# A change to a kernel

A Trainium2 kernel in raw Bass. Each change is traced through the code before it is run; then its result is given, and at the end why.

## The inputs

From the reference program:

~~~python
D_MODEL = 1024
BATCH = 1
SEQ = 256
DEPTH = 2
N_A = DEPTH // 2
PLE_DIM = 256
NORM_EPS = 1e-6
L2_EPS = 1e-6
GDN_QK_HEADS = 8
GDN_V_HEADS = 16
GDN_HEAD_DIM = 128
GDN_CONV = 4
GDN_CHUNK = 64
GDN_QK_W = GDN_QK_HEADS * GDN_HEAD_DIM
GDN_V_W = GDN_V_HEADS * GDN_HEAD_DIM
GDN_CONV_W = 2 * GDN_QK_W + GDN_V_W
GDN_IN_W = GDN_CONV_W + GDN_V_W + 2 * GDN_V_HEADS
NSA_HEADS = 16
NSA_GROUPS = 4
NSA_HEAD_DIM = 64
NSA_REP = NSA_HEADS // NSA_GROUPS
CMP_BLOCK = 32
CMP_STRIDE = 16
CMP_HIDDEN = 256
SEL_BLOCK = 64
SEL_TOPK = 16
WINDOW = 512
Q_BLOCK = 128
FORCED_SCORE = 1e4
NSA_Q_W = NSA_HEADS * NSA_HEAD_DIM
NSA_QG_W = NSA_Q_W + 3 * NSA_HEADS
NSA_KV_W = 6 * NSA_GROUPS * NSA_HEAD_DIM
FFN_HIDDEN = ((8 * D_MODEL + 3 * 256 - 1) // (3 * 256)) * 256
kernel_name = "yoco_gdn_nsa_hybrid"
_drawn_inputs = setup_inputs
def setup_inputs(seed: int = 0) -> dict:
    key = jax.random.key(seed)
    ks = jax.random.split(key, 24)
    f32 = jnp.float32
    n_b = DEPTH - N_A
    def nrm(k, shape, fan_in):
        return jax.random.normal(k, shape, f32) * (fan_in ** -0.5)
    def gain(k, shape):
        return 1.0 + 0.05 * jax.random.normal(k, shape, f32)
    dt = jnp.exp(jax.random.uniform(ks[10], (N_A, GDN_V_HEADS), f32, math.log(1e-3), math.log(1e-1)))
    return {
        "x": jax.random.normal(ks[0], (BATCH, SEQ, D_MODEL), f32),
        "p": jax.random.normal(ks[1], (DEPTH, BATCH, SEQ, PLE_DIM), f32),
        "mix_pre_norm": gain(ks[2], (DEPTH, D_MODEL)),
        "mix_post_norm": gain(ks[3], (DEPTH, D_MODEL)),
        "ffn_pre_norm": gain(ks[4], (DEPTH, D_MODEL)),
        "ffn_post_norm": gain(ks[5], (DEPTH, D_MODEL)),
        "gdn_w_in": nrm(ks[6], (N_A, D_MODEL, GDN_IN_W), D_MODEL),
        "gdn_conv_w": nrm(ks[7], (N_A, GDN_CONV, GDN_CONV_W), GDN_CONV),
        "gdn_a_log": jnp.log(jax.random.uniform(ks[8], (N_A, GDN_V_HEADS), f32, 1.0, 16.0)),
        "gdn_dt_bias": dt + jnp.log(-jnp.expm1(-dt)),
        "gdn_o_norm": gain(ks[9], (N_A, GDN_HEAD_DIM)),
        "gdn_w_out": nrm(ks[11], (N_A, GDN_V_W, D_MODEL), GDN_V_W),
        "kv_norm": gain(ks[12], (D_MODEL,)),
        "kv_w": nrm(ks[13], (D_MODEL, NSA_KV_W), D_MODEL),
        "cmp_pos": 0.1 * jax.random.normal(ks[14], (2, CMP_BLOCK, NSA_HEAD_DIM), f32),
        "cmp_w1": nrm(ks[15], (2, CMP_BLOCK * NSA_HEAD_DIM, CMP_HIDDEN), CMP_BLOCK * NSA_HEAD_DIM),
        "cmp_w2": nrm(ks[16], (2, CMP_HIDDEN, NSA_HEAD_DIM), CMP_HIDDEN),
        "nsa_w_qg": nrm(ks[17], (n_b, D_MODEL, NSA_QG_W), D_MODEL),
        "nsa_w_o": nrm(ks[18], (n_b, NSA_Q_W, D_MODEL), NSA_Q_W),
        "ffn_w_in": nrm(ks[19], (DEPTH, D_MODEL, 2 * FFN_HIDDEN), D_MODEL),
        "ffn_w_out": nrm(ks[20], (DEPTH, FFN_HIDDEN, D_MODEL), FFN_HIDDEN),
        "ple_w_in": nrm(ks[21], (DEPTH, PLE_DIM, D_MODEL), PLE_DIM),
        "ple_w_gate": nrm(ks[22], (DEPTH, D_MODEL, D_MODEL), D_MODEL),
    }
def setup_inputs(seed=0):
    import zlib
    import numpy as np
    out = dict(_drawn_inputs(seed))
    spreads = {}
    factors = {}
    for name, (base, spread) in spreads.items():
        noise = np.random.default_rng([zlib.crc32(name.encode()), seed]).standard_normal(out[name].shape)
        drawn = base * np.exp(spread * noise) if base else spread * noise
        out[name] = __import__('jax').numpy.asarray(drawn.astype(out[name].dtype))
    for name, factor in factors.items():
        out[name] = (out[name] * factor).astype(out[name].dtype)
    return out
~~~

## The kernel

This version passes the check below. Parts that the changes do not touch are left out, as marked.

~~~python
from contextlib import ExitStack
import concourse.bass as bass
from concourse import mybir
P = 128
T = 256
TT = T // P
DM = 1024
KD = DM // P
HK, HV, HD = 8, 16, 128
CONVW = (2 * HK + HV) * HD
FFN = 2816
KF = FFN // P
# ... lines 13 to 16 left out
UW = 256
# ... lines 18 to 29 left out
STAGES = [("qkv", 8), ("z", 4), ("gout", 4), ("fin0", 11), ("fout0", 6), ("pin0", 1), ("gate0", 2),
          ("kv", 3), ("q", 2), ("wo", 2), ("fin1", 11), ("fout1", 6), ("pin1", 1), ("gate1", 2)]
PAIRS = {s[0]: s[1] for s in STAGES}
U0 = {}
_u = 0
for _n, _p in STAGES:
    U0[_n] = _u
# ... lines 37 to 41 left out
RING_OFF = 160
FLIPPED = ("gate0", "kv", "q", "wo", "fin1", "fout1", "pin1")
def place(stage, q):
    if stage.startswith("pin"):
        return 1 if stage in FLIPPED else 0
    return 1 - q if stage in FLIPPED else q
# ... lines 48 to 53 left out
def build(nc, x, p, mix_pre_norm, mix_post_norm, ffn_pre_norm, ffn_post_norm, gdn_w_in, gdn_conv_w, gdn_a_log,
          gdn_dt_bias, gdn_o_norm, gdn_w_out, kv_norm, kv_w, cmp_pos, cmp_w1, cmp_w2, nsa_w_qg, nsa_w_o,
          ffn_w_in, ffn_w_out, ple_w_in, ple_w_gate, out):
    with ExitStack() as ctx:
# ... lines 58 to 61 left out
        raw = sb("w_raw", [P, 2, 8 * UW])
        whi = sb("w_hi", [P, 2, 8 * UW], F32R)
        wlo = sb("w_lo", [P, 2, 8 * UW], F32R)
# ... lines 65 to 191 left out
                if len(shape) > 1 else v
        def over(ap, axis, n):
            shape = list(ap.shape)
            shape.insert(axis, n)
            return ap.unsqueeze(axis).to_broadcast(shape)
        def gain(col, k):
            return vecs[:, col + k:col + k + 1]
        MIXPRE, MIXPOST, FFNPRE, FFNPOST, KVN, ONORM, POS = (0, 8), (16, 24), (32, 40), (48, 56), 64, 72, 96
        landed = [sem("landed0"), sem("landed1")]
        ring = landed + [sem(f"ring{i}") for i in range(2, RING)]
        S = {}
        for name in ("wt_act wt_dve hi_done lo_done hi_first lo_first unit_done x_in x_in1 w_first vec0_in vec_in small_in gain_in "
                     "cst_pool cst_dve mixg_ps mixg_sb xn_act xn_dve xt_ps h_ready "
                     "h_sq sq_ready root_done rpost_done xhi_done xlo_done vec_ps vec_sb pre_root rcol_done rb_ps rpre_done "
                     "res_ps res_sb ss_b fin_ps tr_ps ht_ps g_ps ple_m kv_ps v_sb kv_sb q_sb tk_ps tk_sb ba_ps ba_dve ba_act "
                     "tap_done conv_dve conv_extra conv_done silu_done l2_sq sum_ps sum_sb sumt_ps l2_dve l2_root cum_ps cum_act cum_dve "
                     "gtri_done kq_ps dA_ps dA_ex dQ_ps dQ_ex eq_ps eq_ex a_sb qk_sb qdec_sb kt_ps ktok_sb vt_ps bv_sb w_init "
                     "y_ps y_sb t_ps t_sb ap_sb wp_sb zq_hi zq_lo hi_half wq_hi mk_dve p0_act mx0_dve z_ps w_upd u_ps vn_sb fv_sb s_ps s_sb ks_ps r1_sb o_ps o_sb o_sq on_dve on_root on_rec ot_sb "
                     "ot_ps ohi_done olo_done zs_sb "
                     "sg_done hid_done fhi_done flo_done pt_ps phi_done plo_done sgm_done "
                     "ablk_act ablk_dve pts_act w1_in hid_ps hb_sb hid_sb kc_ps kc_sb "
                     "gt_ps gt_dve gt_done cs_ps cs_dve cs_act pct_ps pct_sb fx_dve "
                     "sc_ps mx_dve p_act rl_dve pw_dve ptr_ps av_ps ahi alo out_st").split():
            S[name] = sem(name)
        def block_copies(copy, v, done):
            for par in range(2):
                for e in range(2):
                    src = ckv[64 * e:64 * e + 64, v].rearrange("p t (n c r) -> p c t n r", c=8, r=2)[:, :, :, :, par]
                    dst = ablk[64 * par:64 * par + 64, v, :, 0:60].rearrange("p c (t e n) -> p c t e n", t=2, e=2)
                    for half in range(2):
                        for t in range(2):
                            last = copy(dst[:, 8 * half:8 * half + 8, t, e, :], src[:, :, t, half:half + NC], *cargs(v))
                        last.then_inc(done, 1)
            copy(ablk[:, v, :, 60], vecs[:, POS + 16 * v:POS + 16 * v + 16], *cargs(v)).then_inc(done, 1)
        def cargs(v):
            return (ACT.Copy,) if v == 0 else ()
        def odd(ap, b):
            return ap.rearrange("p h (m e b) -> p h m e b", e=2, b=b)[:, :, :, 1, :]
        def even(ap, b):
            return ap.rearrange("p h (m e b) -> p h m e b", e=2, b=b)[:, :, :, 0, :]
        def o_low(head):
            j, n = divmod(head, 4)
            return 2 * j + n if n < 2 else HK + 2 * j + n - 2
        def ring_raw(u):
            s = u % RING
            return raw[:, s, :] if s < 2 else gdn[:, 2048 * (s - 2):2048 * (s - 1)]
        def ring_count(u):
            return 32 * (u // RING) + (16 if u % RING == 0 else 32)
        block = ctx.enter_context(nc.Block())
        win = gdn_w_in[0].rearrange("(k p) n -> p k n", p=P)
        wout = gdn_w_out[0].rearrange("(k p) n -> p k n", p=P)
        fin = [ffn_w_in[i].rearrange("(k p) (s n) -> p k s n", p=P, s=2) for i in range(2)]
        fout = [ffn_w_out[i].rearrange("(k p) n -> p k n", p=P) for i in range(2)]
        pin = [ple_w_in[i].rearrange("(k p) n -> p k n", p=P) for i in range(2)]
        pgt = [ple_w_gate[i].rearrange("(k p) n -> p k n", p=P) for i in range(2)]
        wkv = kv_w.rearrange("(k p) n -> p k n", p=P)
        wvv = kv_w.rearrange("(k p) (s n) -> p k s n", p=P, s=3)
        wqg = nsa_w_qg[0].rearrange("(k p) n -> p k n", p=P)
        wwo = nsa_w_o[0].rearrange("(k p) n -> p k n", p=P)
        def source(stage, i, q):
            cols = bass.ds(i * (2 * UW) + q * UW, UW)
            if stage == "qkv":
                return win[:, :, cols]
            return wqg[:, :, cols]
        def wide_source(stage, u):
            if stage == "z":
                return win[:, 4 * (u % 2):4 * (u % 2) + 4, CONVW + (u // 2) * NW:CONVW + (u // 2 + 1) * NW]
            if stage == "gout":
                return wout[:, 4 * (u % 4):4 * (u % 4) + 4, (u // 4) * NW:(u // 4 + 1) * NW]
            if stage[:4] == "fout":
                k = sum(FOUT_K[:u % 6])
                return fout[int(stage[4])][:, k:k + FOUT_K[u % 6], (u // 6) * NW:(u // 6 + 1) * NW]
            w = wwo if stage == "wo" else pgt[int(stage[4])]
# ... lines 265 to 268 left out
        def _(sp):
            def halves(q, dst, src, n):
                for e in range(2):
                    part = slice(0, n // 2) if e == 0 else slice(n // 2, n)
                    sp.dma_start(dst[:, part, :], src[:, part, :]).then_inc(landed[q], 16)
            def pairs(q, src):
                dst = raw[:, q, :].rearrange("p (k s n) -> p k s n", s=2, n=UW)
                for e in range(2):
                    sp.dma_start(dst[:, :, e, :], src[:, :, e, :]).then_inc(landed[q], 16)
            def load(stage, i, q):
                halves(q, raw[:, q, :].rearrange("p (k n) -> p k n", n=UW), source(stage, i, q), KD)
            def load_wide(stage, u):
                n = unit_width(stage, u)
                if stage.startswith("pin"):
                    halves(u, raw[:, u, 0:n].rearrange("p (k n) -> p k n", n=NW),
                           pin[int(stage[3])][:, u, :].rearrange("p (c n) -> p c n", n=NW), 2)
                    return
                halves(u % 2, raw[:, u % 2, 0:n].rearrange("p (k n) -> p k n", n=NW), wide_source(stage, u), n // NW)
            def load_fin(layer, i, q):
                pairs(q, fin[layer][:, 4 * q:4 * q + 4, :, bass.ds(i * UW, UW)])
            def load_kv(u):
# ... lines 290 to 292 left out
                halves(u % 2, raw[:, u % 2, :].rearrange("p (k n) -> p k n", n=UW), kv_source(u), KD)
            sp.dma_start(h[:, 0, :], x[0, 0:P, :]).then_inc(S["x_in"], 16)
            sp.dma_start(h[:, 1, :], x[0, P:T, :]).then_inc(S["x_in1"], 16)
            first = raw[:, 0, :].rearrange("p (k n) -> p k n", n=UW)
            sp.dma_start(first[:, 0:4, :], source("qkv", 0, 0)[:, 0:4, :]).then_inc(S["w_first"], 16)
            sp.dma_start(first[:, 4:8, :], source("qkv", 0, 0)[:, 4:8, :]).then_inc(landed[0], 16)
            for u in range(1, 2 * PAIRS["qkv"]):
                if u >= RING:
                    sp.wait_ge(S["lo_done"], u - RING + 1)
                dst, src = ring_raw(u).rearrange("p (k n) -> p k n", n=UW), source("qkv", u // 2, u % 2)
                for part in (slice(0, 4), slice(4, 8)):
                    sp.dma_start(dst[:, part, :], src[:, part, :]).then_inc(ring[u % RING], 16)
            def stream(stage):
                for u in range(2 * PAIRS[stage]):
                    sp.wait_ge(S["lo_done"], U0[stage] + u - 1)
                    load_wide(stage, u)
            def ffn_weights(layer):
                with sp.Fori(0, PAIRS["fin0"]) as i:
                    for q in range(2):
                        sp.wait_ge(S["lo_done"], i * 2 + (U0[f"fin{layer}"] + q - 1))
# ... lines 313 to 318 left out
            for u in range(6):
                sp.wait_ge(S["lo_done"], U0["kv"] + u - 1)
                load_kv(u)
            for i in range(PAIRS["q"]):
                for q in range(2):
                    sp.wait_ge(S["lo_done"], U0["q"] + 2 * i + q - 1)
                    load("q", i, q)
            stream("wo")
# ... lines 327 to 334 left out
        def _(pool):
            g = nc.gpsimd
            def small_transfers():
                pool.wait_ge(landed[0], 16)
                pool.wait_ge(landed[1], 32)
# ... lines 340 to 349 left out
                for n, row in ((0, mix_post_norm[0]), (1, ffn_post_norm[0])):
                    pool.dma_start(pgain[:, n, :], row.partition_broadcast(P)).then_inc(S["gain_in"], 16)
            n = [0]
            def sel(dst, src, op, fill, base, pattern, cm):
                if n[0]:
                    pool.wait_ge(S["cst_pool"], n[0])
                g.affine_select(out=dst, in_=src, compare_op=op, fill=fill, base=base, pattern=pattern,
                                channel_multiplier=cm).then_inc(S["cst_pool"], 1)
                n[0] += 1
            pool.wait_ge(S["cst_dve"], 2)
            sel(ident[:, :], ident[:, :], ALU.not_equal, 1.0, 0, [[-1, P]], 1)
            pool.wait_ge(S["cst_dve"], N_DCST)
            sel(tri_le[:, :], ones[:, :], ALU.is_ge, 0.0, 0, [[1, P]], -1)
            sel(tri_gt[:, :], ones[:, :], ALU.is_gt, 0.0, 0, [[-1, P]], 1)
            sel(identb[:, :], ident[:, :], ALU.is_ge, 0.0, 0, [[0, P]], 0)
            sel(causb[:, :], causb[:, :], ALU.is_ge, NEG, 0, [[-1, P]], 1)
            sel(cmask[:, :, :], cmask[:, :, :], ALU.is_ge, NEG, -31, [[P, TT], [-16, NC]], 1)
            for v in range(1, LV):
                b = 1 << v
                m = masks[:, v, :].rearrange("p (m b) -> p m b", b=b)
                sel(m, m, ALU.is_ge, 0.0, 0, [[-b, P // b], [0, b]], 1)
                sel(m, m, ALU.is_ge, 0.0, b - 1, [[b, P // b], [0, b]], -1)
            for base in (0, -P):
                sel(even0[:, :], even0[:, :], ALU.not_equal, 1.0, base, [[-1, P]], 2)
            sel(rmask[:, :], rmask[:, :], ALU.is_ge, 0.0, 0, [[-NC, NR]], 1)
            sel(rmask[:, :], rmask[:, :], ALU.is_ge, 0.0, NC - 1, [[NC, NR]], -1)
            assert n[0] == N_CST
            small_transfers()
            w1 = cmp_w1.rearrange("v (c p) n -> p v c n", p=P)
            for part in range(8):
                pool.wait_ge(S["unit_done"], U0["fin0"] + 2 * part + 2)
                pool.dma_start(pw1[:, part // 4, 4 * (part % 4):4 * (part % 4) + 4, :],
                               w1[:, part // 4, 4 * (part % 4):4 * (part % 4) + 4, :]).then_inc(S["w1_in"], 16)
# ... lines 383 to 388 stand in the diff
            def transpose(o, i):
                return nc.tensor.transpose(o, i, ident[:, :])
            def unit_products(q, b, xh, xl, tile, k, start, stop):
                o, col = bank(b, 2, T)[:, tile, :], k * UW + tile * P
                mm(o, whi[:, q, col:col + P], xh(k), start=start, stop=False, skip_group_check=True)
                mm(o, whi[:, q, col:col + P], xl(k), start=False, stop=False, skip_group_check=True)
                return mm(o, wlo[:, q, col:col + P], xh(k), start=False, stop=stop, skip_group_check=True)
            def stage_unit(name, q, xh, xl, i, b):
                pe.wait_ge(S["lo_done"], i * 2 + (U0[name] + q + 1))
                for tile in range(2):
                    for k in range(KD):
                        last = unit_products(place(name, q), b, xh, xl, tile, k, k == 0, k == KD - 1)
                last.then_inc(S["unit_done"], 1)
            def token_products(q, n, b, xs, a, kk, k0, first, end):
                hi, lo = xs(k0 + kk, a)
                o, w_h, w_l = bank(b, NW), whi[:, q, kk * NW:(kk + 1) * NW], wlo[:, q, kk * NW:(kk + 1) * NW]
                mm(o, hi, w_h, start=first and kk == 0, stop=False, skip_group_check=True)
                mm(o, hi, w_l, start=False, stop=False, skip_group_check=True)
                return mm(o, lo, w_h, start=False, stop=end and kk == n - 1, skip_group_check=True)
            def unit_by_k(q, n, banks, xs, k0, first, end, ready=None):
                for kk in range(n):
                    if ready:
                        ready(k0 + kk)
                    for a in range(TT):
                        last = token_products(q, n, banks[a], xs, a, kk, k0, first, end)
                last.then_inc(S["unit_done"], 1)
            def unit_by_token(q, n, banks, xs, k0, first, end, first_done=None, ready=None, between=None):
                for a in range(TT):
                    for kk in range(n):
                        if ready:
                            ready(k0 + kk, a)
                        last = token_products(q, n, banks[a], xs, a, kk, k0, first, end)
                    if a == 0:
# ... lines 422 to 425 left out
                last.then_inc(S["unit_done"], 1)
# ... lines 427 to 434 left out
            def token(a):
                return slice(a * P, (a + 1) * P)
# ... lines 437 to 450 left out
            def post_stage(name, ks, banks, xs, ready=None, after_first=None):
                per = len(ks)
                for c in range(2):
                    for u in range(per):
                        pe.wait_ge(S["lo_done"], U0[name] + c * per + u + 1)
                        k0 = sum(ks[:u])
                        if u < per - 1:
                            unit_by_k(place(name, u % 2), ks[u], banks[c], xs, k0, u == 0, False, ready if c == 0 else None)
                        else:
                            unit_by_token(place(name, u % 2), ks[u], banks[c], xs, k0, u == 0, True, "res_ps",
# ... lines 461 to 463 left out
            def logit_rows(c0, n, b, hi_k, lo_k):
                o, cols = ps[0:n, b, 0:T], slice(c0, c0 + n)
# ... lines 466 to 500 left out
            for k in range(KD):
# ... lines 502 to 504 left out
                if k == 4:
                    pe.wait_ge(S["lo_done"], 1)
                for tile in range(2):
                    last = unit_products(0, QKV_BANKS[0], x_hi, x_lo, tile, k, k == 0 and tile == 0, k == KD - 1)
            last.then_inc(S["unit_done"], 1)
# ... lines 510 to 541 left out
            def delta(j):
# ... lines 543 to 569 left out
                def y_products(v, c):
# ... lines 571 to 577 left out
                    for n in range(2):
                        pair = slice(2 * n, 2 * n + 2)
# ... lines 580 to 603 left out
                def z_part(part):
                    q, kk = divmod(part, 4)
                    if kk < 3:
                        pe.wait_ge(S["zq_lo"], 3 * (2 * j + q) + kk + 1)
                    else:
                        pe.wait_ge(S["lo_done"], U0["z"] + 2 * j + q + 1)
# ... lines 610 to 613 left out
                    if kk == 3:
                        last.then_inc(S["unit_done"], 1)
# ... lines 616 to 697 left out
            def ffn_and_ple(layer):
# ... lines 699 to 710 left out
                def block_(i, par, before=None):
                    banks = (2 * par, 2 * par + 1)
                    pe.wait_ge(S["lo_done"], i * 2 + (U0[fin_] + 1))
                    unit_by_k(place(fin_, 0), 4, banks, x_tok, 0, True, False)
                    if before:
                        before()
                    pe.wait_ge(S["lo_done"], i * 2 + (U0[fin_] + 2))
                    unit_by_token(place(fin_, 1), 4, banks, x_tok, 4, False, True, "fin_ps")
# ... lines 719 to 723 left out
                pe.wait_ge(S["lo_done"], U0[fin_] + 1)
                unit_by_token(place(fin_, 0), 4, (0, 1), x_tok, 0, True, False, None, first_operand)
                pe.wait_ge(S["lo_done"], U0[fin_] + 2)
                unit_by_token(place(fin_, 1), 4, (0, 1), x_tok, 4, False, True, "fin_ps",
# ... lines 728 to 746 left out
                for u in range(2):
                    pe.wait_ge(S["lo_done"], U0[pin_] + u + 1)
                    for c in range(2):
                        for a in range(TT):
                            o, s, col = bank(4 + 2 * c + a, NW), place(pin_, u), u * DM + c * NW
                            mm(o, phl[:, u, token(a)], whi[:, s, col:col + NW], start=u == 0, stop=False, skip_group_check=True)
                            mm(o, phl[:, u, token(a)], wlo[:, s, col:col + NW], start=False, stop=False, skip_group_check=True)
                            last = mm(o, phl[:, 2 + u, token(a)], whi[:, s, col:col + NW], start=False, stop=u == 1,
                                      skip_group_check=True)
                    last.then_inc(S["unit_done"], 1)
                    turned_rows(u, hb + 4, gate_spot)
                g0 = x0 + 16
                for c in range(2):
                    for u in range(2):
                        pe.wait_ge(S["lo_done"], U0[gate_] + 2 * c + u + 1)
                        if u == 0:
                            pe.wait_ge(S["xlo_done"], g0 + (2, 4)[c])
                        unit_by_token(place(gate_, u), 4, ((2, 3), (0, 1))[c], x_tok, 4 * u, u == 0, u == 1, "g_ps" if u else None,
# ... lines 765 to 774 left out
            pe.wait_ge(S["lo_done"], U0["kv"] + 1)
            unit_by_token(place("kv", 0), 4, (2, 3), big_tok8, 0, True, False, None,
                          lambda k, a: pe.wait_ge(S["xlo_done"], 28 + k + 1), lambda: shared_turned(1))
            pe.wait_ge(S["lo_done"], U0["kv"] + 2)
            unit_by_token(place("kv", 1), 4, (2, 3), big_tok8, 4, False, True, "kv_ps",
# ... lines 780 to 825 left out
            halves = (slice(0, 64), slice(64, 128))
# ... lines 827 to 911 left out
            post_stage("wo", (4, 4), ((4, 5), (2, 3)), big_tok8, lambda k: pe.wait_ge(S["alo"], k + 1),
# ... lines 913 to 915 left out
        def _(act):
# ... lines 917 to 921 left out
            def split(stage, q, i=0):
                u = i * 2 + (U0[stage] + q)
# ... lines 924 to 926 left out
                else:
                    act.wait_ge(landed[q], i * 32 + (16 * U0[stage] + 16 + 16 * q - RING_OFF))
                if stage.startswith("pin"):
                    act.wait_ge(S["unit_done"], U0[stage] - 1)
                elif stage.startswith("gate") and q == 0 and isinstance(i, int) and i == 0:
                    act.wait_ge(S["unit_done"], U0[stage] - 2)
                elif not isinstance(u, int) or u >= 2:
                    act.wait_ge(S["unit_done"], u - 1)
                c0 = DM * q if stage.startswith("pin") else 0
                A(whi[:, place(stage, q), c0:c0 + n], ring_raw(u) if stage == "qkv" else raw[:, q, 0:n],
                  ACT.Copy).then_inc(S["hi_done"], 1)
            def split_halves(stage, q):
                act.wait_ge(landed[q], 16 * U0[stage] + 16 + 16 * q - RING_OFF)
                act.wait_ge(S["unit_done"], U0[stage] + q - 1)
                for part, done in ((slice(0, 2 * NW), "hi_half"), (slice(2 * NW, 4 * NW), "hi_done")):
                    A(whi[:, place(stage, q), part], raw[:, q, part], ACT.Copy).then_inc(S[done], 1)
# ... lines 943 to 958 left out
            def x_item(n, dst, src, scale=None):
                if n >= 2:
                    act.wait_ge(S["xlo_done"], n - 1)
                if scale is None:
                    A(dst, src, ACT.Copy).then_inc(S["xhi_done"], 1)
                else:
                    A(dst, src, ACT.Copy, scale=scale).then_inc(S["xhi_done"], 1)
# ... lines 966 to 970 left out
            def squares_of_y(n, name, banks, c, a):
                if a == 0:
                    act.wait_ge(S["res_ps"], 2 * n + c + 1)
                else:
                    act.wait_ge(S["unit_done"], U0[name] + PAIRS[name] * (c + 1))
# ... lines 976 to 1004 left out
            A(xn[:, 0, :], h[:, 0, :], ACT.Copy, scale=rcol[:, 0:1]).then_inc(S["xn_act"], 1)
            act.wait_ge(S["mixg_sb"], 1)
            for k in range(KD):
                act.wait_ge(S["xt_ps"], k + 1)
                A(xhi[:, k, :], bank((k + 1) % 8, T), ACT.Copy, scale=mixg[:, k:k + 1]).then_inc(S["xhi_done"], 1)
                if k == 1:
                    act.wait_ge(S["w_first"], 16)
                    A(whi[:, 0, 0:4 * UW], raw[:, 0, 0:4 * UW], ACT.Copy).then_inc(S["hi_first"], 1)
                if k == 3:
                    act.wait_ge(landed[0], 16)
                    A(whi[:, 0, 4 * UW:], raw[:, 0, 4 * UW:], ACT.Copy).then_inc(S["hi_done"], 1)
            split("qkv", 1)
            table(ACT.Silu)
            def taps(u):
                act.wait_ge(S["unit_done"], u + 1)
# ... lines 1020 to 1023 left out
                for n in range(2):
                    A(acc[:, u % 4, n, :], bank(QKV_BANKS[u % 4], 2, T)[:, n, :], ACT.Copy,
# ... lines 1026 to 1032 left out
            for u in range(14):
# ... lines 1034 to 1037 left out
                if u == 3:
                    act.wait_ge(S["small_in"], 16 * 9)
                    A(wtok[:, 0, :, 0:2 * HV], wba, ACT.Copy).then_inc(S["wt_act"], 1)
                    A(wtok[:, 0, :, 2 * HV:], wgt, ACT.Copy).then_inc(S["wt_act"], 1)
# ... lines 1042 to 1047 left out
            def quarter(u, part):
                q = u % 2
                if part == 0:
                    act.wait_ge(landed[q], 16 * (u - q) + 16 + 16 * q - RING_OFF)
                    act.wait_ge(S["unit_done"], u - 1)
                c4 = slice(part * 512, (part + 1) * 512)
                A(whi[:, q, c4], raw[:, q, c4], ACT.Copy).then_inc(S["hi_done" if part == 3 else "zq_hi"], 1)
            def z_quarter(m):
                if m < 32:
                    quarter(U0["z"] + m // 4, m % 4)
# ... lines 1058 to 1064 left out
            def delta(j):
                def turned(v, c):
                    act.wait_ge(S["t_ps"], 12 * j + 2 * (v - 1) + c + 1)
                    A(TTp[:, c], bank((5, 1)[c], 2, P), ACT.Copy).then_inc(S["t_sb"], 1)
                def w_packed(v, c):
                    act.wait_ge(S["w_upd"], 14 * j + 2 * (v - 1) + c + 1)
                    act.wait_ge(S["w_init"], 2 * j + c + 1)
                    A(Wp[:, c].rearrange("p n (h i) -> p (n h) i", i=64).rearrange("p h (m b) -> p h m b", b=1 << v),
                      even(W[:, c], 1 << v), ACT.Copy).then_inc(S["wp_sb"], 1)
                def a_packed(v):
# ... lines 1075 to 1078 left out
                    A(Ap[:, v % 2].rearrange("p h (m b) -> p h m b", b=1 << v),
                      even(dA.rearrange("p c h i -> p (c h) i"), 1 << v), ACT.Copy).then_inc(S["ap_sb"], 1)
                if j:
                    act.wait_ge(S["u_ps"], 2 * j)
                for c in range(2):
                    A(even(W[:, c], 1), even(over(ident[:, :], 1, 4), 1), ACT.Copy).then_inc(S["w_init"], 1)
# ... lines 1085 to 1091 left out
                A(ktok, bank(5, 2, 2, P), ACT.Copy).then_inc(S["ktok_sb"], 1)
# ... lines 1093 to 1109 left out
                A(Ss, bank(2, 4, P), ACT.Copy).then_inc(S["s_sb"], 1)
# ... lines 1111 to 1115 left out
                act.wait_ge(S["unit_done"], U0["z"] + 2 * j + 2)
# ... lines 1117 to 1128 left out
                else:
                    for part in range(4):
                        quarter(U0["gout"], part)
# ... lines 1132 to 1136 left out
            def o_out(c, j):
# ... lines 1138 to 1140 left out
                A(osb[:, c], bank((1, 3)[c], 4, P), ACT.Copy).then_inc(S["o_sb"], 1)
# ... lines 1142 to 1148 left out
            def o_split_hi_part(j, banks):
                for half in range(2):
                    act.wait_ge(S["ot_ps"], 2 * j + half + 1)
                    A(osplit[:, 2 * HK + 4 * j + 2 * half:2 * HK + 4 * j + 2 * half + 2, :], bank(banks[half], 2, T), ACT.Copy,
# ... lines 1153 to 1161 left out
            def ffn_and_ple(layer):
# ... lines 1163 to 1169 left out
                def silu_part(i, par, a):
                    if a == 0:
                        act.wait_ge(S["fin_ps"], i + (blocks + 1))
                    else:
                        act.wait_ge(S["unit_done"], i * 2 + (U0[fin_] + 2))
                    A(sil[:, par, a, :], bank(2 * par + a, 2, T)[:, 0, :], ACT.Silu,
                      scale=rcol[:, a:a + 1]).then_inc(S["sg_done"], 1)
                def hidden_hi(i, par):
                    act.wait_ge(S["tr_ps"], i + (blocks + 1))
                    A(big[:, bass.ds(i * 2, 2), :], bank(4 + par, 2, T), ACT.Copy).then_inc(S["fhi_done"], 1)
# ... lines 1180 to 1199 left out
                def extra(u):
                    if u == 2:
                        hidden_hi(10, 0)
                    if u == 3:
                        act.wait_ge(S["pt_ps"], layer + 1)
                        A(phl[:, 0:2, :], bank(6, 2, T), ACT.Copy).then_inc(S["phi_done"], 1)
# ... lines 1206 to 1214 left out
                def sigmoid(c, a):
                    if a == 0:
                        act.wait_ge(S["g_ps"], 2 * layer + c + 1)
                    else:
                        act.wait_ge(S["unit_done"], U0[gate_] + 2 * c + 2)
# ... lines 1220 to 1243 left out
            A(vtk[:, 0], bank(2, 2, T), ACT.Copy, scale=rcol[:, 0:1]).then_inc(S["v_sb"], 1)
            split("kv", 1, 1)
            A(vtk[:, 1], bank(3, 2, T), ACT.Copy, scale=rcol[:, 1:2]).then_inc(S["v_sb"], 1)
            act.wait_ge(S["rb_ps"], 1)
            A(rpre[:, :], bank(1, T), ACT.Copy).then_inc(S["rpre_done"], 1)
            A(rq, bank(1, T), ACT.Copy, scale=ND ** -0.5).then_inc(S["rpre_done"], 1)
# ... lines 1250 to 1262 left out
            split("q", 0, 1)
            split("q", 1, 1)
            act.wait_ge(S["gt_dve"], 2)
            A(gates[:, :, :], gates[:, :, :], ACT.Sigmoid).then_inc(S["gt_done"], 1)
            table(ACT.Exp)
            def cmp_exp(hf):
                act.wait_ge(S["cs_dve"], 9 * hf + 4)
                A(cs[:, hf], cs[:, hf], ACT.Exp).then_inc(S["cs_act"], 1)
            def cmp_copy(hf, b):
                act.wait_ge(S["pct_ps"], hf + 1)
                A(pct[0:60, 2 * hf:2 * hf + 2, :], ps[0:60, b, 0:512].rearrange("p (a b) -> p a b", a=2),
                  ACT.Copy).then_inc(S["pct_sb"], 1)
            def exps(p):
                for e in range(2):
                    i, s1, s0 = 2 * (p % 2) + e, bank(2 + 2 * e, 2, T), bank(3 + 2 * e, 2, P)
                    act.wait_ge(S["mx0_dve"], 2 * p + e + 1)
                    if p >= 2:
                        act.wait_ge(S["ptr_ps"], 4 * p + 2 * e - 6)
                    for b in range(2):
                        last = A(pr0[:, p % 2, e, b, :], s0[:, b, :], ACT.Exp, bias=hst[:, i, 1, b:b + 1],
                                 accum_out=hst[:, i, 2, b:b + 1])
                    last.then_inc(S["p0_act"], 1)
                    act.wait_ge(S["mx_dve"], 2 * p + e + 1)
                    for b in range(2):
                        last = A(pr1[:, p % 2, e, b, :], s1[:, b, :], ACT.Exp, bias=hst[:, i, 1, 2 + b:3 + b],
                                 accum_out=hst[:, i, 2, 2 + b:3 + b])
                    last.then_inc(S["p_act"], 1)
            def turned(p, e):
                if p >= 2:
                    act.wait_ge(S["av_ps"], p - 1)
                for b in range(2):
                    act.wait_ge(S["ptr_ps"], 4 * p + 2 * e + b + 1)
                    A(pts[:, p % 2, e, b], bank(6 + b, 3, P), ACT.Copy).then_inc(S["pts_act"], 1)
# ... lines 1296 to 1308 stand in the diff
            turned(0, 1)
            exps(1)
            cmp_copy(0, 0)
            for p in range(1, 8):
# ... lines 1313 to 1320 stand in the diff
                if p == 3:
                    cmp_copy(1, 7)
                if p < 7:
                    exps(p + 1)
                if p == 1:
                    cmp_exp(1)
            out_hi(7)
            post(2, "wo", ((4, 5), (2, 3)), "fin1")
            ffn_and_ple(1)
        @block.vector
        def _(dve):
            V = nc.vector
            stt = V.scalar_tensor_tensor
            def split(stage, q, i=0):
                u = i * 2 + (U0[stage] + q)
                n = unit_width(stage, i * 2 + q) if isinstance(i, int) else 4 * NW
                dve.wait_ge(S["hi_done"], u + 1)
                s, c0 = place(stage, q), DM * q if stage.startswith("pin") else 0
                V.tensor_tensor(wlo[:, s, c0:c0 + n], ring_raw(u) if stage == "qkv" else raw[:, q, 0:n], whi[:, s, c0:c0 + n],
                                ALU.subtract).then_inc(S["lo_done"], 1)
            def split_half(stage, q, part):
                if part:
                    dve.wait_ge(S["hi_done"], U0[stage] + q + 1)
                else:
                    dve.wait_ge(S["hi_half"], (0 if stage == "fin0" else 2) + q + 1)
                cols = slice(2 * NW * part, 2 * NW * (part + 1))
                s = place(stage, q)
                last = V.tensor_tensor(wlo[:, s, cols], raw[:, q, cols], whi[:, s, cols], ALU.subtract)
                if part:
                    last.then_inc(S["lo_done"], 1)
            for t, v in ((rows, 0.0), (ident[:, :], 0.0), (epsc[:, 0:1], EPS), (epsc[:, 1:2], 1.0), (ones[:, :], 1.0),
                         (causb[:, :], 0.0), (cmask[:, :, :], 0.0), (kcz[:, :, :, :], 0.0), (rmask[:, :], 1.0),
                         (masks[:, :, :], 1.0), (even0[:, :], 0.0), (selt[:, :], 0.0)):
                V.memset(t, v).then_inc(S["cst_dve"], 1)
            dve.wait_ge(S["cst_dve"], N_DCST)
            V.memset(selt[:, 15:16], 1.0).then_inc(S["cst_dve"], 1)
            def rstd(n):
                dve.wait_ge(S["pre_root"], n)
                V.reciprocal(rcol[:, :], rcol[:, :]).then_inc(S["rcol_done"], 1)
            def x_item(n, dst, src, hi, scale=None):
                dve.wait_ge(S["xhi_done"], n + 1)
                if scale is None:
                    V.tensor_tensor(dst, src, hi, ALU.subtract).then_inc(S["xlo_done"], 1)
                else:
                    stt(out=dst, in0=src, scalar=scale, in1=hi, op0=ALU.mult, op1=ALU.subtract).then_inc(S["xlo_done"], 1)
            dve.wait_ge(S["mixg_ps"], 1)
            V.tensor_copy(mixg[:, :], bank(0, 16)).then_inc(S["mixg_sb"], 1)
            rstd(1)
            dve.wait_ge(S["rcol_done"], 1)
            dve.wait_ge(S["x_in1"], 16)
            V.tensor_scalar(xn[:, 1, :], h[:, 1, :], rcol[:, 1:2], None, ALU.mult).then_inc(S["xn_dve"], 1)
            dve.wait_ge(S["mixg_sb"], 1)
            for k in range(KD):
                x_item(k, xlo[:, k, :], bank((k + 1) % 8, T), xhi[:, k, :], mixg[:, k:k + 1])
                if k == 1:
                    dve.wait_ge(S["hi_first"], 1)
                    V.tensor_tensor(wlo[:, 0, 0:4 * UW], raw[:, 0, 0:4 * UW], whi[:, 0, 0:4 * UW],
                                    ALU.subtract).then_inc(S["lo_first"], 1)
                if k == 3:
                    dve.wait_ge(S["hi_done"], 1)
                    V.tensor_tensor(wlo[:, 0, 4 * UW:], raw[:, 0, 4 * UW:], whi[:, 0, 4 * UW:],
                                    ALU.subtract).then_inc(S["lo_done"], 1)
# ... lines 1383 to 1387 left out
            def conv(u):
                s, n0 = u % 4, 4 * u
                dve.wait_ge(S["tap_done"], 2 * u + 2)
                for m, j in enumerate((2, 1, 0)):
                    for n in range(2):
                        if m:
                            dve.wait_ge(S["conv_dve"], n0 + 2 * (m - 1) + n + 1)
                        late = acc[:, s, n, 3 - j:]
                        stt(out=late, in0=bank(QKV_BANKS[s], 2, T)[:, n, 0:T - 3 + j], scalar=cw[:, j, 2 * u + n:2 * u + n + 1],
                            in1=late, op0=ALU.mult, op1=ALU.add).then_inc(
# ... lines 1398 to 1454 left out
            for u in range(15):
# ... lines 1456 to 1460 left out
                if u == 4:
                    for n, (cols, w) in enumerate(((slice(0, 2 * HV), wba), (slice(2 * HV, 80), wgt))):
                        dve.wait_ge(S["wt_act"], n + 1)
                        V.tensor_tensor(wtok[:, 1, :, cols], w, wtok[:, 0, :, cols], ALU.subtract).then_inc(S["wt_dve"], 1)
# ... lines 1465 to 1477 left out
            def quarter(u, part):
                q = u % 2
                if part == 3:
                    dve.wait_ge(S["hi_done"], u + 1)
                else:
                    dve.wait_ge(S["zq_hi"], 3 * (u - U0["z"]) + part + 1)
                c4 = slice(part * 512, (part + 1) * 512)
                V.tensor_tensor(wlo[:, q, c4], raw[:, q, c4], whi[:, q, c4],
                                ALU.subtract).then_inc(S["lo_done" if part == 3 else "zq_lo"], 1)
            def z_quarter(m):
                if m < 32:
                    quarter(U0["z"] + m // 4, m % 4)
# ... lines 1490 to 1492 left out
            def delta(j):
# ... lines 1494 to 1508 left out
                def update(v, c):
# ... lines 1510 to 1515 left out
                    V.tensor_tensor(w, w if v else odd(over(ident[:, :], 1, 4), 1), z, ALU.subtract).then_inc(S["w_upd"], 1)
# ... lines 1517 to 1569 left out
                else:
                    for part in range(4):
                        quarter(U0["gout"], part)
# ... lines 1573 to 1590 left out
            def o_split_lo_part(j, banks):
                for half in range(2):
                    dve.wait_ge(S["ohi_done"], 2 * j + half + 1)
                    lo, hi = o_low(4 * j + 2 * half), 2 * HK + 4 * j + 2 * half
                    stt(out=osplit[:, lo:lo + 2, :], in0=bank(banks[half], 2, T), scalar=vecs[:, ONORM:ONORM + 1],
                        in1=osplit[:, hi:hi + 2, :], op0=ALU.mult, op1=ALU.subtract).then_inc(S["olo_done"], 1)
# ... lines 1597 to 1609 left out
            def post(n, name, banks, following, ready, extra=None, x_part=None):
# ... lines 1611 to 1627 left out
                for a in range(TT):
# ... lines 1629 to 1635 left out
                    for hh in range(2):
                        part = slice(hh * NW, (hh + 1) * NW)
# ... lines 1638 to 1641 left out
            def ffn_x_part(layer, a, ks):
                for k in ks:
                    tok = slice(a * P, (a + 1) * P)
                    x_item((8, 44)[layer] + (k // 4) * 8 + a * 4 + k % 4, xlo[:, k, tok],
                           bank(4 + 2 * a + k % 2, 4, P)[:, k // 2, :], xhi[:, k, tok], gain(FFNPRE[layer], k))
            def ffn_and_ple(layer):
# ... lines 1648 to 1655 left out
                def hidden_lo(i, par):
                    dve.wait_ge(S["fhi_done"], i + (blocks + 1))
                    V.tensor_tensor(big[:, bass.ds(i * 2 + KF, 2), :], bank(4 + par, 2, T), big[:, bass.ds(i * 2, 2), :],
                                    ALU.subtract).then_inc(S["flo_done"], 1)
# ... lines 1660 to 1679 left out
                def extra(u):
                    if u == 2:
                        hidden_lo(10, 0)
                    if u == 3:
                        dve.wait_ge(S["phi_done"], layer + 1)
                        V.tensor_tensor(phl[:, 2:4, :], bank(6, 2, T), phl[:, 0:2, :], ALU.subtract).then_inc(S["plo_done"], 1)
# ... lines 1686 to 1722 left out
            def times_row(dst, b, stage, u, row, done):
                dve.wait_ge(S["unit_done"], U0[stage] + u + 1)
# ... lines 1725 to 1732 left out
            for b in range(2):
                dve.wait_ge(S["unit_done"], U0["kv"] + 5 + b)
                for e in range(2):
                    src = slice(64 * e, 64 * e + 64)
# ... lines 1737 to 1768 left out
            def cmp_shifted(hf, b):
# ... lines 1770 to 1774 left out
                csw(V.tensor_tensor(csf, csf, over(m, 2, NC), ALU.subtract))
# ... lines 1776 to 1783 left out
                g4 = gates[:, :, :].rearrange("p a (h b) -> p a h b", b=3)
                csw(V.tensor_tensor(w.rearrange("p (a h) -> p a h", a=TT), l.rearrange("p (a h) -> p a h", a=TT),
                                    g4[:, :, 8 * hf:8 * hf + 8, 0], ALU.mult))
                csw(V.tensor_tensor(csf, csf, over(w, 2, NC), ALU.mult))
            n_rl = [0]
            def weights(p, e):
                i, par, head = 2 * (p % 2) + e, p % 2, 2 * p + e
                dve.wait_ge(S["p_act"], 2 * p + e + 1)
                l = hst[:, i, 2, :]
                l2 = l.rearrange("p (a b) -> p a b", a=TT)
                V.reciprocal(l, l).then_inc(S["rl_dve"], 1)
                dve.wait_ge(S["rl_dve"], n_rl[0] + 1)
                stt(out=l2, in0=l2, scalar=1e30, in1=gates[:, :, 3 * head + 1:3 * head + 3], op0=ALU.min,
                    op1=ALU.mult).then_inc(S["rl_dve"], 1)
                n_rl[0] += 2
                dve.wait_ge(S["rl_dve"], n_rl[0])
                for b in range(2):
                    V.tensor_scalar(pr0[:, par, e, b, :], pr0[:, par, e, b, :], l[:, b:b + 1], None, ALU.mult)
                    V.tensor_scalar(pr1[:, par, e, b, :], pr1[:, par, e, b, :], l[:, 2 + b:3 + b], None,
                                    ALU.mult).then_inc(S["pw_dve"], 1)
            def out_lo(p):
                dve.wait_ge(S["ahi"], p + 1)
                V.tensor_tensor(big[:, KD + p, :], bank(p % 2, T), big[:, p, :], ALU.subtract).then_inc(S["alo"], 1)
            split("q", 0, 1)
            q_out(0)
            dve.wait_ge(S["gt_ps"], 1)
            for a in range(TT):
                V.tensor_scalar(gates[:, a, :], bank(7, TT, 3 * NH)[:, a, :], rcol[:, a:a + 1], None,
                                ALU.mult).then_inc(S["gt_dve"], 1)
            split("q", 1, 1)
            q_out(1)
            dve.wait_ge(S["kc_ps"], 2)
            for e in range(2):
# ... lines 1817 to 1833 stand in the diff
                                ALU.mult).then_inc(S["fx_dve"], 1)
            for t in range(TT):
                for e in range(2):
                    maxima(0, e, t)
            cmp_shifted(0, 6)
            weights(0, 0)
            weights(0, 1)
            q_out(2)
            for t in range(TT):
                for e in range(2):
                    maxima(1, e, t)
            cmp_weighted(0)
            q_out(3)
            for p in range(1, 8):
                weights(p, 0)
                if p < 7:
                    maxima(p + 1, 0, 0)
                    maxima(p + 1, 1, 0)
                weights(p, 1)
                if p < 7:
                    maxima(p + 1, 0, 1)
                    maxima(p + 1, 1, 1)
                if p == 1:
                    cmp_shifted(1, 1)
# ... lines 1858 to 1867 stand in the diff
    return nc
_INS = ["x", "p", "mix_pre_norm", "mix_post_norm", "ffn_pre_norm", "ffn_post_norm", "gdn_w_in", "gdn_conv_w",
        "gdn_a_log", "gdn_dt_bias", "gdn_o_norm", "gdn_w_out", "kv_norm", "kv_w", "cmp_pos", "cmp_w1", "cmp_w2",
        "nsa_w_qg", "nsa_w_o", "ffn_w_in", "ffn_w_out", "ple_w_in", "ple_w_gate"]
def kernel(**inputs):
    import numpy as np
    import concourse.bacc as bacc
    from concourse.bass_utils import run_bass_kernel_spmd
    nc = bacc.Bacc("TRN2", target_bir_lowering=False, num_devices=1)
    arrays, args = {}, []
    for name in _INS:
        a = np.ascontiguousarray(inputs[name])
        arrays[f"in_{name}"] = a
        args.append(nc.dram_tensor(f"in_{name}", a.shape, mybir.dt.from_np(a.dtype), kind="ExternalInput").ap())
    out = nc.dram_tensor("out_h", inputs["x"].shape, F32, kind="ExternalOutput").ap()
    build(nc, *args, out)
    r = run_bass_kernel_spmd(nc, [arrays], core_ids=[0])
    return r.results[0]["out_h"]
~~~

## The check

Each version is built for the chip and then run in the instruction-level simulator with its race detector on. The run must end, and the outputs must be finite and agree with the reference within bounds. A version can fail by a data race, a semaphore race, a deadlock, NaN or inf, wrong values, a read of memory that it has not written, or a refusal by the build. The simulator fills memory that was never written with NaN and refuses most reads of bytes that still belong to an earlier tile. The race detector takes semaphore waits and drains, with what follows from them, as order. Queue order serves between TensorE's matmuls and transposes, except in the row-tile case below; on another engine it does not order a compute instruction's write after an earlier compute instruction's read, whatever the distance. It also counts as data races, when nothing orders them, two engines on one PSUM bank and 32-partition quadrant, reads included; two matmuls from different row tiles of one tiling mode into one bank and quadrant; and two Pool instructions in which different Q7 cores both read or both write the same 16 partitions, the cores being counted from each operand's start partition. A wait on an engine's compute instruction covers its earlier compute instructions. Most reads of SBUF or PSUM bytes last written under another tensor's name are refused, padding included.

## Change 1, to the kernel above

~~~diff
--- before.py
+++ after.py
@@ -383,6 +383,21 @@
             for n, row in ((0, mix_post_norm[1]), (1, ffn_post_norm[1])):
                 pool.wait_ge(S["res_sb"], 4 * n + 4)
                 pool.dma_start(pgain[:, n, :], row.partition_broadcast(P)).then_inc(S["gain_in"], 16)
+            for u in range(2):
+                s = place("wo", u)
+                pool.wait_ge(landed[u], 16 * U0["wo"] + 16 + 16 * u - RING_OFF)
+                pool.wait_ge(S["unit_done"], U0["wo"] + u - 1)
+                pool.wait_ge(S["lo_done"], U0["wo"] + u)
+                for part in range(4):
+                    c4 = slice(part * 512, (part + 1) * 512)
+                    if part < 3:
+                        g.tensor_copy(whi[:, s, c4], raw[:, u, c4]).then_inc(S["wq_hi"], 1)
+                        pool.wait_ge(S["wq_hi"], 3 * u + part + 1)
+                    else:
+                        g.tensor_copy(whi[:, s, c4], raw[:, u, c4]).then_inc(S["hi_done"], 1)
+                        pool.wait_ge(S["hi_done"], U0["wo"] + u + 1)
+                    last = g.tensor_tensor(wlo[:, s, c4], raw[:, u, c4], whi[:, s, c4], ALU.subtract)
+                last.then_inc(S["lo_done"], 1)
         @block.tensor
         def _(pe):
             mm = nc.tensor.matmul
@@ -1296,13 +1311,6 @@
             def out_hi(p):
                 act.wait_ge(S["av_ps"], p + 1)
                 A(big[:, p, :], bank(p % 2, T), ACT.Copy).then_inc(S["ahi"], 1)
-            def wo_quarter(m):
-                u, part = divmod(m, 4)
-                if part == 0:
-                    act.wait_ge(landed[u], 16 * U0["wo"] + 16 + 16 * u - RING_OFF)
-                    act.wait_ge(S["unit_done"], U0["wo"] + u - 1)
-                c4 = slice(part * 512, (part + 1) * 512)
-                A(whi[:, place("wo", u), c4], raw[:, u, c4], ACT.Copy).then_inc(S["hi_done" if part == 3 else "wq_hi"], 1)
             exps(0)
             cmp_exp(0)
             turned(0, 0)
@@ -1313,8 +1321,6 @@
                 if p > 1:
                     out_hi(p - 1)
                 turned(p, 0)
-                for m in ((0,), (1,), (2,), (3,), (4,), (5,), (6, 7))[p - 1]:
-                    wo_quarter(m)
                 turned(p, 1)
                 if p == 1:
                     out_hi(0)
@@ -1817,17 +1823,6 @@
                 half = slice(64 * e, 64 * e + 64)
                 V.tensor_copy(kcz[half, :, e, :], ps[half, 6, 0:60].rearrange("p (g n) -> p g n", g=NG)).then_inc(S["kc_sb"], 1)
             V.tensor_copy(vrep[0:60], ps[0:60, 7, 0:256].rearrange("p (g d) -> p g d", g=NG)).then_inc(S["kc_sb"], 1)
-            def wo_quarter(m):
-                u, part = divmod(m, 4)
-                if part == 3:
-                    dve.wait_ge(S["hi_done"], U0["wo"] + u + 1)
-                else:
-                    dve.wait_ge(S["wq_hi"], 3 * u + part + 1)
-                c4 = slice(part * 512, (part + 1) * 512)
-                s = place("wo", u)
-                last = V.tensor_tensor(wlo[:, s, c4], raw[:, u, c4], whi[:, s, c4], ALU.subtract)
-                if part == 3:
-                    last.then_inc(S["lo_done"], 1)
             dve.wait_ge(S["kc_sb"], 3)
             for g in range(NG):
                 V.tensor_tensor(vz[0:60, g], over(vrep[0:60, g], 1, NR), over(rmask[0:60, :], 2, ND),
@@ -1858,10 +1853,6 @@
                 if p == 2:
                     cmp_weighted(1)
                 out_lo(p - 1)
-                if p >= 3:
-                    wo_quarter(p - 3)
-            for m in (5, 6, 7):
-                wo_quarter(m)
             out_lo(7)
             post(2, "wo", ((4, 5), (2, 3)), "fin1", 12, None, lambda a, ks: ffn_x_part(1, a, ks))
             ffn_and_ple(1)
~~~

### Trace

1. The hunks, in order.
- Pool: after the `pgain` loop, a loop over `u in range(2)`. It waits on `landed[u]`, `unit_done` and `lo_done`. Four times it copies 512 columns `raw` -> `whi` and subtracts into `wlo`. It increments `wq_hi`, `hi_done` and `lo_done`.
- ACT: the definition of `wo_quarter` goes (waits on `landed`, `unit_done`; increments of `hi_done`, `wq_hi`).
- ACT: its calls in the loop over `p` go.
- DVE: the definition of `wo_quarter` goes (waits on `hi_done`, `wq_hi`; `lo_done` increments).
- DVE: its calls, m = 0..4 in the loop and 5, 6, 7 after it, go.
Let W = U0["wo"]. Stage wo has `PAIRS` 2, so four units W..W+3.

2. Are the operands legal on Pool? `raw`, `whi` and `wlo` are SBUF tensors, so the rule that GpSimd cannot reach PSUM is not touched. Copy and elementwise subtract exist there. `whi` and `wlo` are F32R outputs as before; the Trainium skill does not say that Pool cannot write that type, and the printed code shows no prior Pool write of it. This stays a small unknown.

3. Slots. "wo" is in `FLIPPED`, so `place("wo", 0)` = 1 and `place("wo", 1)` = 0. For u = 0 Pool writes slot 1. Its last q user is unit W-2 (q = 0). `pool.wait_ge(S["unit_done"], U0["wo"] + u - 1)` gives W-1 completed units, so W-2 has been multiplied. For u = 1 the slot is 0, last used by unit W-1, and the wait is unit_done >= W. Both slots are free when written.

4. Does Pool read `raw` after the load and before the next load? It waits on the same `landed` value as the removed ACT code. SP loads wo unit 2 into raw 0 after `lo_done` >= W+1 and unit 3 into raw 1 after W+2. Pool's increments come from the last `tensor_tensor`, and a wait on it covers the earlier copies. For raw 0, the third value's contributors are ordered: Pool first waits `lo_done` >= W, so all q units have been counted by DVE.

5. Read after write inside Pool. u = 0: part 0 increments `wq_hi` to 1 and waits for 1; parts 1 and 2 use 2 and 3; part 3 takes `hi_done` to W+1 and waits for it. u = 1: `wq_hi` 4, 5, 6, then `hi_done` >= W+2. All operands start at partition 0, so each core keeps its own 16 partitions. The next copy touches other columns than the preceding subtraction. Data order within Pool is good.

6. Can Pool be stuck? Its earlier instructions wait for `unit_done` counts of fin0 ahead of the `w1_in` loads, and for `res_sb` 4 and 8, which belong to the first layer's posts. PE's q units need no wo split. Pool therefore reaches the block and finishes without waiting for anything later than q. No cycle appears.

7. Counter order at the start of wo. Before Pool's first `hi_done`, `lo_done` >= W has been waited for; each DVE `lo_done` followed the `hi_done` of its unit, so `hi_done` is at least W, and ACT's next split, of unit W+2, waits for a load issued after `lo_done` >= W+1, so it is exactly W. Unit W is then clean. That entry closes.

8. Counter order at the end. Units W+2 and W+3 are still split by ACT and DVE, inside `post(2, "wo", ...)`, since PE waits for `lo_done` up to W+4 and no Pool code makes those. Formerly ACT made every `hi_done` in this stretch and DVE every `lo_done`, so each counter was ordered. Now Pool makes W+1 and W+2 and ACT makes W+3. Question: is ACT's increment for unit W+2 ordered after Pool's for unit W+1?

9. `split("wo", 0, 1)` on ACT has `u` = W+2. It waits `landed[0]` for that unit's load and `unit_done` >= u-1 = W+1. The load was issued after `lo_done` >= W+1, which is Pool's unit W. `unit_done` W+1 is PE's completion of wo unit W, for which PE waited `lo_done` >= W+1 and the `alo` values. Neither chain contains Pool's second trip. So ACT may add to `hi_done` while Pool is still in parts 0 to 3 of u = 1.

10. Consequence: Pool's `pool.wait_ge(S["hi_done"], U0["wo"] + u + 1)` with u = 1 is >= W+2. The value is W+1 before it. Either Pool's own part 3 copy or ACT's split of unit W+2 can bring W+2. Met by ACT's, the wait would let the subtraction read `whi[:, 0, 1536:2048]` with its copy unfinished.

11. The same on `lo_done`. DVE's split of unit W+2 waits `hi_done` >= W+3, which needs Pool's part 3 copy but not the following subtraction. DVE can then increment `lo_done` beside Pool's increment for W+1. PE's `S["lo_done"]` wait at W+2, before wo unit 1, and SP's wait at W+2 for unit 3 can be met by either.

12. Could something unseen close this? The body of ACT's `post` is left out. If it squared y for c = 0 before splitting W+2, `res_ps` >= 5 would follow PE's wait for W+2, and the counters would be ordered. Printed lines do not show it. The `unit_done` >= u-1 wait is built for splitting as soon as the slot frees, so a split ahead of the squares is the likelier layout.

13. Does timing help? Pool would start around the end of q and has attention's loop over `p` to finish in, so values would come out right. That is no ordering for a detector that does not count timing.

14. Removed waits. ACT's `landed` and `unit_done` waits for W and W+1 are superseded by larger values in its later splits. DVE's removed `hi_done` waits likewise, since it later waits for W+3. PE takes the new slots through `lo_done`. No data access loses its order apart from the ambiguity above.

15. Weighing: slots, loads and Pool's own hazards hold. The fault is that `hi_done` and `lo_done` pass from Pool back to ACT and DVE without a wait for Pool's last increment. The forecast is a semaphore race at the `hi_done` wait of Pool's second unit or the `lo_done` wait at W+2; the remaining doubt is the unprinted order inside `post`.

Verdict before the run: it fails with a semaphore race (chance of passing: 29 in 100).

### Result

The version failed with a semaphore race.

~~~text
SemaphoreRace: Activation (I-6853) increments semaphore 108:hi_done from 84 to 85 and is not ordered after Pool (I-495)'s wait for it >= 84, which can be met by Pool (I-493) (incremented it to 84) and also by this update: on hardware the wait may pass after either.
~~~

## Trying a fix

Steps 8 to 10 found it: `U0["wo"]` is 82, Pool's part 3 copy (I-493) makes `hi_done` 84, its wait (I-495) asks for 84, and Activation's I-6853 adds 85. ACT needs a wait on Pool's last `lo_done`, 84, before `post`; that covers step 11 too.

~~~diff
--- before.py
+++ after.py
@@ -1332,4 +1332,5 @@
                     cmp_exp(1)
             out_hi(7)
+            act.wait_ge(S["lo_done"], U0["wo"] + 2)
             post(2, "wo", ((4, 5), (2, 3)), "fin1")
             ffn_and_ple(1)
~~~

Pool's 84th `lo_done` follows its `hi_done` wait and subtraction, so ACT's 85th `hi_done` now comes after both. DVE's 85th `lo_done` waits for `hi_done` 85 and follows too, so the new wait is unambiguous. Pool needs only the q units, its loads and its own counts, so no cycle appears. What remains is a hazard that the removed ACT and DVE waits covered in left-out lines, or Pool's rounding into F32R; both look less likely than a pass. Chance of passing: 85 in 100.

The patched version passed the check.

The pass confirms that ACT's wait on `lo_done` orders its later `hi_done` increments after Pool's trips; the patched version was not run on a chip. That cures the fault and keeps all of Pool's splits. It gives up the overlap of ACT's work in `post` with Pool's second trip. The tries' "ACT needs a wait" is too strong: counting Pool's part 3 copies on `wq_hi`, with DVE's `hi_done` waits lowered to match, is another way to mend `hi_done`. It would leave `lo_done` in need of an order of its own. That the line covers `lo_done` too was not tested alone.

## Why change 1 failed

For a wait for at least a count, an uncounted increment is safe if it is ordered after the wait or after the increments that the wait counted; ACT's was ordered after neither. The message states the danger. In the kernel before the change, ACT alone raised `hi_done` in this stretch and DVE alone `lo_done`.

Chip harm is unclear: the Trainium skill's page "GPSIMD Engine Reference" has each core take its own share of instructions in turn, and the subtraction reads partitions that its own core wrote.

The trace in hindsight. The trace's forecast was right. Steps 9 and 10 decided it and hold. Step 5's "Data order within Pool is good" needs step 10's limit: for part 3 of the second unit it rests on the `hi_done` wait that the message faults. Step 12 guessed at the left-out body of `post`; the message settles that no unseen wait there orders ACT's increment. Step 13's timing is a guess, not run. Step 15's "slots, loads and Pool's own hazards hold" is too wide: it needs the same limit as step 5, and by step 11 the load of unit 3 into `raw` 1 may rest on a `lo_done` count that DVE met before Pool's last subtraction. Step 2's doubt about F32R on Pool is settled for the check by the patched version, which keeps those writes and passes. Step 11's second fault, on `lo_done`, is likely in the failing code, but no message names it and the body of DVE's `post` is left out: DVE's printed wait for `hi_done` >= 85 does not cover Pool's last subtraction. In the patched version it does, since ACT makes that increment only after waiting for `lo_done` >= 84.

To carry over. When part of a run of increments on one counting semaphore moves to another engine, check for each wait near the hand-over that the next engine's increment is ordered after it or after the increments it counts, and do the same for every counter moved.
